# A change to a kernel

A Trainium2 kernel in raw Bass. Each change is traced through the code before it is run; then its result is given, and at the end why.

## The inputs

From the reference program:

~~~python
D_MODEL = 1024
BATCH = 1
SEQ = 2048
DEPTH = 1
CHUNK = 64
N_MIXERS = 2
N_POOL_LAYERS = (DEPTH + N_MIXERS - 1) // N_MIXERS
N_GLA_LAYERS = DEPTH // N_MIXERS
POOL_WIDTH = D_MODEL
POOL_WINDOWS = (2, 4, 8, 16)
POOL_GROUPS = len(POOL_WINDOWS)
POOL_GROUP_DIM = POOL_WIDTH // POOL_GROUPS
GLA_HEADS = 4
GLA_KEY_WIDTH = D_MODEL // 2
GLA_VALUE_WIDTH = D_MODEL
GLA_HEAD_K = GLA_KEY_WIDTH // GLA_HEADS
GLA_HEAD_V = GLA_VALUE_WIDTH // GLA_HEADS
GLA_GATE_RANK = 16
GLA_GATE_NORMALIZER = 16.0
GLA_IN_WIDTH = 2 * GLA_KEY_WIDTH + 2 * GLA_VALUE_WIDTH + GLA_GATE_RANK
RMS_EPS = 1e-6
GRID_W = 64
NA_W = D_MODEL // 2
NA_HEAD_DIM = 64
NA_HEADS = NA_W // NA_HEAD_DIM
NA_KH = 8
NA_KW = 16
ML_W = D_MODEL // 2
ML_HEADS = 4
ML_HEAD_DIM = ML_W // ML_HEADS
MIX_W = NA_W + ML_W
ML_CHUNK = 64
CONV_W = 5
EPS = 1e-6
IN_SPLITS = (NA_W,) * 4 + (ML_W,) * 5 + (ML_HEADS,) * 4
IN_W = 4 * NA_W + 5 * ML_W + 4 * ML_HEADS
_drawn_inputs = setup_inputs
def setup_inputs(seed=0):
    out = dict(first_inputs(seed))
    for name, value in second_inputs(seed + 1).items():
        if name != "x":
            out[name + "_2"] = value
    return out
def setup_inputs(seed=0):
    import zlib
    import numpy as np
    out = dict(_drawn_inputs(seed))
    spreads = {}
    factors = {'norm_w': 3.917,
     'pool_group_b': 5.295,
     'final_norm_w': 2.858,
     'b_ada_2': 4.042,
     'norm_w_2': 2.854,
     'conv_b_2': 64.0,
     'rpb_2': 8.0,
     'ml_norm_w_2': 3.64}
    for name, (base, spread) in spreads.items():
        noise = np.random.default_rng([zlib.crc32(name.encode()), seed]).standard_normal(out[name].shape)
        drawn = base * np.exp(spread * noise) if base else spread * noise
        out[name] = __import__('jax').numpy.asarray(drawn.astype(out[name].dtype))
    for name, factor in factors.items():
        out[name] = (out[name] * factor).astype(out[name].dtype)
    return out
~~~

## The kernel

This version passes the check below. Parts that the changes do not touch are left out, as marked.

~~~python
from contextlib import ExitStack
import concourse.bass as bass
from concourse import mybir
F32 = mybir.dt.float32
F32R = mybir.dt.float32r
ALU = mybir.AluOpType
ACT = mybir.ActivationFunctionType
P = 128
S = 2048
D = 1024
KT = D // P
NT = S // P
TB = 4
# ... lines 14 to 45 left out
    def sem(self, name, step=1, kind="engine"):
# ... lines 47 to 56 left out
    def dsem(self, name, kind="queue"):
        return self.sem(name, 16, kind)
    def dsems(self, name, n, kind="queue"):
# ... lines 60 to 70 left out
    def at(self, name, kb, shape, dt=F32):
        self.uid += 1
        return self.nc.alloc_sbuf_tensor_at(f"{name}_{self.uid}", list(shape), dt, offset=BASE + int(kb * 1024))
# ... lines 74 to 109 left out
class Norm:
    def __init__(self, k, hT, ident, mhalf, pairs):
        self.k, self.hT, self.ident, self.mhalf = k, hT, ident, mhalf
        self.tp = [pairs[m % 2 if m < 4 else 0] for m in range(NT)]
        early = [k.at(f"xe{i}", 96 + 4 * i, [P, D]) for i in range(4)]
        late = [k.at(f"xl{i}", (198, 202, 168)[i], [P, D]) for i in range(3)]
        self.x = [early[m % 4] if m < 12 else late[m % 3] for m in range(NT)]
        self.junk = [k.at("je", 112, [P, D]), k.at("jl", 172, [P, D])]
        self.st = k.at("nst", 206.78125, [P, NT, 3])
# ... lines 119 to 122 left out
    def load(self, e, w, m, place_read=None):
        if 4 <= m < 12:
            w.wait_ge(*self.turned.ge(2 * (m - 4) + 2))
        if m == 14:
            w.wait_ge(*place_read)
        if m == 15:
            w.wait_ge(*self.turned.ge(2 * 12 + 2))
        s, _ = self.x_in[m]
        e.dma_start(self.x[m][:], self.k.io["x"][0][m * P:(m + 1) * P, :]).then_inc(*s.inc())
    def square(self, e, w, m, place_read):
# ... lines 133 to 137 left out
        e.activation(self.junk[m >= 12][:], self.x[m][:], ACT.Square, accum_out=self.st[:, m, 0:1]).then_inc(*self.ssq.inc())
# ... lines 139 to 147 left out
    def stat(self, e, w, m):
        w.wait_ge(*self.ssq.ge(m + 1))
        e.tensor_scalar(self.st[:, m, 1:2], self.st[:, m, 0:1], 1.0 / D, EPS, ALU.mult, ALU.add).then_inc(*self.mean.inc())
# ... lines 151 to 160 left out
    def power(self, e, w, m):
        w.wait_ge(*self.mean.ge(m + 1))
        e.tensor_tensor(self.st[:, m, 2:3], self.st[:, m, 1:2], self.mhalf[:], ALU.pow).then_inc(*self.rstd.inc())
# ... lines 164 to 171 left out
class Mixer:
    def __init__(self, k, hT, banks, norm):
# ... lines 174 to 204 left out
        self.cols = [x for g in range(4) for x in (g * 256, g * 256 + P, D + g * 256, D + g * 256 + P)]
        self.order = [(4 * g + a, tb) for g in range(4) for tb in range(TB) for a in ((0, 1, 2, 3) if g else (2, 3, 0, 1))]
        self.rank = {u: u + 2 * KT if u < 2 else u + 2 * KT - 2 for u in range(16)}
        self.at = {x: n for n, x in enumerate(self.order)}
        self.bank = [n % 4 if n < 16 else (n - 16) % 5 for n in range(64)]
        self.pg = [banks[b] for b in self.bank]
        self.before = [max((p for p in range(n) if self.bank[p] == self.bank[n]), default=None) for n in range(64)]
# ... lines 212 to 231 left out
    def sp(self, e, out):
# ... lines 233 to 238 left out
        def gate_weights(g):
            w.wait_ge(*self.wp_full.ge(4 * g + 4))
            e.dma_start(self.rawg[:], self.win[:, :, D + g * 256:D + g * 256 + 256]).then_inc(*self.rawg_in.inc())
# ... lines 242 to 267 left out
        norm.load(e, w, 0)
        norm.load(e, w, 1)
        e.dma_start(self.nw[:], io["norm_w"][0].rearrange("(j p) -> p j", p=P), allow_slow_non_contiguous=True).then_inc(*self.nw_in.inc())
        e.dma_start(self.rawg[:, :, 0:P], self.win[:, :, D:D + P]).then_inc(*self.rawg_in.inc())
        e.dma_start(self.rawg[:, :, P:2 * P], self.win[:, :, D + P:D + 2 * P]).then_inc(*self.rawg2_in.inc())
        norm.load(e, w, 2)
        norm.load(e, w, 3)
        u_weights(0)
        group_w(0)
        for m in range(4, 8):
            norm.load(e, w, m)
# ... lines 279 to 281 left out
        for n, (u, tb) in enumerate(self.order):
            g, a = u // 4, u % 4
            if n < 8:
                norm.load(e, w, 8 + n, self.wp_full.ge(4))
# ... lines 286 to 300 left out
    def act(self, e, out):
# ... lines 302 to 314 left out
        def first_unit(a):
            w.wait_ge(*(self.rawg_in, self.rawg2_in)[a].ge(1))
            w.wait_ge(*self.nw_in.ge(1))
            for x in range(KT):
                e.activation(self.wu[2 + a][:, 0, x], self.rawg[:, x, a * P:(a + 1) * P], ACT.Copy,
                             scale=self.nw[:, x:x + 1]).then_inc(*self.w_hi.inc())
# ... lines 321 to 680 left out
class FirstOut:
    BANKS = (3, 4, 0, 1, 2, 5)
    def __init__(self, k, banks, mixer, ident, mhalf):
        self.k, self.mixer, self.ident, self.mhalf = k, mixer, ident, mhalf
        self.wv = k.io["pool_out_w"][0].rearrange("(k p) n -> p k n", p=P)
        self.pg, self.tp = [banks[i] for i in self.BANKS], banks[6:8]
        self.ws = [k.at(f"ws{i}", 32 * i, [P, 2, 4, D], F32R) for i in range(2)]
        self.ys = [k.at(f"ys{i}", 64 + 32 * i, [P, 2, KT, W], F32R) for i in range(2)]
        self.hr, self.xr = [k.at(f"hr{i}", 128 + 4 * i, [P, D]) for i in range(4)], k.at("xr", 144, [P, D])
        self.h1r = [k.at(f"h1{i}", 148 + 4 * i, [P, D]) for i in range(2)]
        self.A, self.B, self.fw, self.nw = k.at("A", 156, [P, D]), k.at("B", 168, [P, D]), k.at("fw", 172, [P, D]), k.at("onw", 184.25, [P, D])
        self.raw = [k.at(f"oraw{i}", 160 + 2 * i, [P, W]) for i in range(4)]
        self.tr = [k.at(f"tr{i}", 176 + 4 * i, [P, KT, P]) for i in range(2)]
        self.st = k.at("ost", 204, [P, NT, 6])
        self.raw_in, self.x_in, self.row_in = k.dsems("oraw_in", 4), k.dsem("ox_in"), k.dsem("row_in")
        self.hi, self.lo, self.full, self.added, self.scale = k.sem("o_hi"), k.sem("o_lo"), k.sem("o_full"), k.sem("added"), k.sem("scale")
# ... lines 697 to 704 left out
        self.before = {m: m - 5 for m in range(5, NT)}
    def split_to(self, n):
# ... lines 707 to 710 left out
        return self.ws[a // 4][:, 0, a % 4, sl], self.ws[a // 4][:, 1, a % 4, sl]
    def bank(self, m, c):
        return self.pg[(2 * m + c) % 6]
    def load(self, e, w, n):
        kind, a, b = self.jobs[n]
        if n >= 4:
            w.wait_ge(*self.lo.ge(n - 3))
        else:
            w.wait_ge(*self.mixer.w_lo.ge(30))
        if kind == "y":
            self.mixer.stored(w, b, a)
            src = self.k.yT[b * P:(b + 1) * P, a * W:(a + 1) * W]
        else:
            src = self.wv[:, a, b * W:(b + 1) * W]
        e.dma_start(self.raw[n % 4][:], src).then_inc(*self.raw_in[n % 4].inc())
# ... lines 726 to 739 left out
    def ahead_sp(self, e, w, n):
        for j in self.ahead[n]:
            self.load(e, w, j)
# ... lines 743 to 748 left out
    def sp(self, e, proj, gw):
        k, io, mixer = self.k, self.k.io, self.mixer
        w = Waits(e)
        def residual(m):
            if m:
                w.wait_ge(*self.added.ge(2 * m))
            e.dma_start(self.xr[:], io["x"][0][m * P:(m + 1) * P, :]).then_inc(*self.x_in.inc())
        w.wait_ge(*mixer.full.ge(64))
        residual(0)
        e.dma_start(self.A[:], k.mod[0, D:2 * D].partition_broadcast(P)).then_inc(*self.row_in.inc())
# ... lines 759 to 761 left out
        for n in self.later[0]:
            self.load(e, w, n)
        e.dma_start(self.B[:], k.mod[0, 0:D].partition_broadcast(P)).then_inc(*self.row_in.inc())
        e.dma_start(self.fw[:], io["final_norm_w"].partition_broadcast(P)).then_inc(*self.row_in.inc())
        for m in range(1, NT):
            for n in self.later[m]:
                self.load(e, w, n)
# ... lines 769 to 786 left out
    def turn_act(self, e, w, m):
        if m >= 2:
            w.wait_ge(*self.t_st[m % 2].ge(m // 2))
        elif m == 0:
            w.wait_ge(*self.scale.ge(1))
# ... lines 792 to 822 left out
    def add(self, e, w, m):
        for c in range(2):
# ... lines 825 to 829 left out
            e.tensor_tensor(self.hr[m % 4][:, sl], self.bank(m, c), self.xr[:, sl], ALU.add).then_inc(*self.added.inc())
    def average(self, e, w, m):
        w.wait_ge(*self.ssq.ge(m + 1))
        e.tensor_scalar(self.st[:, m, 1:2], self.st[:, m, 0:1], 1.0 / D, EPS, ALU.mult, ALU.add).then_inc(*self.mean.inc())
    def norm(self, e, w, m):
        w.wait_ge(*self.rstd.ge(m + 1))
        w.wait_ge(*self.row_in.ge(4))
        e.scalar_tensor_tensor(out=self.h1r[m % 2][:], in0=self.hr[m % 4][:], scalar=self.st[:, m, 2:3], in1=self.fw[:],
                               op0=ALU.mult, op1=ALU.mult).then_inc(*self.normed.inc())
    def average2(self, e, w, m):
        w.wait_ge(*self.ssq2.ge(m + 1))
        e.tensor_scalar(self.st[:, m, 4:5], self.st[:, m, 3:4], 1.0 / D, EPS, ALU.mult, ALU.add).then_inc(*self.mean2.inc())
    def modulate(self, e, w, m):
        w.wait_ge(*self.rstd2.ge(m + 1))
        w.wait_ge(*self.scale.ge(1))
        w.wait_ge(*self.normed.ge(m + 1))
        e.scalar_tensor_tensor(out=self.hr[m % 4][:], in0=self.h1r[m % 2][:], scalar=self.st[:, m, 5:6], in1=self.A[:],
                               op0=ALU.mult, op1=ALU.mult).then_inc(*self.scale.inc())
        w.wait_ge(*self.scale.last())
# ... lines 849 to 857 left out
    def dve(self, e, proj, gw):
        w = Waits(e)
        for m in range(NT):
            for n in self.later[m]:
                self.split_low(e, w, n)
            if m == 1:
                w.wait_ge(*self.row_in.ge(4))
                e.scalar_tensor_tensor(out=self.A[:], in0=self.A[:], scalar=1.0, in1=self.nw[:], op0=ALU.add, op1=ALU.mult).then_inc(*self.scale.inc())
# ... lines 866 to 883 left out
    def power(self, e, w, m):
        w.wait_ge(*self.mean.ge(m + 1))
        e.tensor_tensor(self.st[:, m, 2:3], self.st[:, m, 1:2], self.mhalf[:], ALU.pow).then_inc(*self.rstd.inc())
    def power2(self, e, w, m):
        w.wait_ge(*self.mean2.ge(m + 1))
        e.tensor_tensor(self.st[:, m, 5:6], self.st[:, m, 4:5], self.mhalf[:], ALU.pow).then_inc(*self.rstd2.inc())
# ... lines 890 to 926 left out
    def pe(self, e):
        mixer = self.mixer
        w = Waits(e)
        for m in range(NT):
# ... lines 931 to 941 left out
            for x in range(KT):
                w.wait_ge(*self.lo.ge(self.job[("y", m // 4, x)] + 1))
                w.wait_ge(*self.lo.ge(self.job[("w", x, 1)] + 1))
                for c in range(2):
                    sl = slice(c * W, (c + 1) * W)
                    t = mm3(e, self.bank(m, c), y[:, 0, x, o:o + P], y[:, 1, x, o:o + P],
                            self.ws[x // 4][:, 0, x % 4, sl], self.ws[x // 4][:, 1, x % 4, sl], x == 0, x == KT - 1)
# ... lines 949 to 952 left out
class GatedWeights:
    def __init__(self, k, out):
# ... lines 955 to 958 left out
        self.row = k.at("grow", 200, [P, D])
        self.row_in, self.raw_in, self.st = k.dsem("grow_in"), k.dsems("gw_in", 2), k.dsems("gw_st", 2, "pool")
# ... lines 961 to 966 left out
    def sp(self, e, w, m):
        k = self.k
        if m == 3:
# ... lines 970 to 972 left out
            e.dma_start(self.row[:], k.mod[0, 2 * D:3 * D].partition_broadcast(P)).then_inc(*self.row_in.inc())
# ... lines 974 to 1004 left out
PLAN = [("nz", 0), ("nz", 1), ("nz", 2), ("mk", 0), ("mk", 1), ("mk", 2), ("mk", 3), ("mq", 0), ("mq", 1), ("mq", 2),
# ... lines 1006 to 1008 left out
class Proj:
    FIRST = 5
    SLOT = (0, 1, 2, 3, 4, 0, 1, 2, 3, 0, 1, 2, 3, 4, 0, 1, 2, 3, 4, 0, 1, 2, 3, 4)
    BANKS = (0, 1, 2, 5, 3, 4, 6, 7)
    def __init__(self, k, banks, out, gw):
# ... lines 1014 to 1020 left out
        self.st = [k.at(f"st{i}", 184 + 2 * i, [P, W]) for i in range(2)]
# ... lines 1022 to 1035 left out
        work = [(PLAN[u][0], u, tb) for tb in range(TB) for u in range(self.FIRST)] + [("gates", 0, tb) for tb in range(TB)]
        for u in range(self.FIRST, len(PLAN)):
            name, j = PLAN[u]
            if name in ROW_BLOCKS:
                work += [(name, u, m) for m in range(NT) if j == 0]
            else:
                work += [(name, u, tb) for tb in range(TB)]
        self.work = work
        self.freed = {}
        for n, (name, u, tb) in enumerate(work):
# ... lines 1046 to 1049 left out
        self.prior = {u: max((x for x in range(u) if self.SLOT[x] == self.SLOT[u]), default=None) for u in range(len(PLAN))}
        jobs = [("h", 0, 0), ("h", 0, 1), ("h", 0, 2), ("h", 0, 3), ("w", 0)]
        self.early = {12: (0, 2), 13: (2, 4), 14: (4, 5)}
        self.ahead, self.after, nu = {}, {}, 5
        for n, (name, u, tb) in enumerate(work):
# ... lines 1055 to 1070 left out
            self.after[n] = (first, len(jobs))
# ... lines 1072 to 1076 left out
        for n, (name, u, tb) in enumerate(work):
# ... lines 1078 to 1083 left out
        for n, (name, u, tb) in enumerate(work):
# ... lines 1085 to 1088 left out
        self.mo0 = next(n for n, x in enumerate(work) if x[0] == "mo")
        self.row0 = [next(n for n, y in enumerate(work) if y[0] == x) for x in ROW_BLOCKS]
        self.mv0 = next(n for n, x in enumerate(work) if x[0] == "mv")
        self.g0 = g0 = self.mv0 - 1
        self.place = [n % 8 if n < g0 else (g0 + (n - g0) % 5) % 8 for n in range(len(work))]
# ... lines 1094 to 1100 left out
    def stored(self, i):
        return sum(1 for x in range(i % 2, i + 1, 2) if self.work[self.users[x]][0] != "nv")
    def v_stored(self, i):
        return sum((4, 6)[self.work[self.users[x]][2] % 2] for x in range(i % 2, i + 1, 2) if self.work[self.users[x]][0] == "nv")
    def stored_all(self, w, name):
        last = max(n for n, x in enumerate(self.work) if x[0] == name)
# ... lines 1107 to 1133 left out
    def load(self, e, w, n):
        j = self.jobs[n]
        if j[0] == "gates" or n in self.passing:
            return
        i = self.rawn[n]
        if i >= 2:
            w.wait_ge(*self.lo.ge(next(x for x, y in self.rawn.items() if y == i - 2) + 1))
        else:
            w.wait_ge(*self.out.lo.ge(48))
        r = self.raw[i % 2]
        if j[0] == "h":
            for m in range(4 * j[1], 4 * j[1] + 4):
                w.wait_ge(*self.out.t_st[m % 2].ge(m // 2 + 1))
            dst = r[:].rearrange("p k c -> p (k c)").rearrange("p (a t) -> p a t", a=2)
            src = self.hsrc[:, 2 * j[2]:2 * j[2] + 2, j[1] * W:(j[1] + 1) * W]
# ... lines 1149 to 1154 stand in the diff
            w.wait_ge(*self.lo.ge(self.job[("h", 1, x)] + 1))
        for m in range(4 * tb, 4 * tb + 4):
            w.wait_ge(*self.out.t_st[m % 2].ge(m // 2 + 1))
        src = self.hsrc[:, 2 * x:2 * x + 2, tb * W:(tb + 1) * W]
        e.dma_start(self.hraw[tb - 1][x][:], src).then_inc(*self.out.raw_in[x].inc())
# ... lines 1160 to 1196 left out
    def early_sp(self, e, w, m):
        for n in range(*self.early.get(m, (0, 0))):
            self.load(e, w, n)
        if m == 15:
            self.load(e, w, self.job[("w", 1)])
# ... lines 1202 to 1214 left out
    def sp(self, e, fast, states):
        k, io, out, work = self.k, self.k.io, self.out, self.work
        w = Waits(e)
        for n, (name, u, m) in enumerate(work):
            for x in range(*self.ahead[n]):
                if x != self.job[("w", 1)]:
                    self.load(e, w, x)
# ... lines 1222 to 1230 left out
                e.dma_start(self.br[:], io["b_in_2"][0, 6 * W:7 * W].partition_broadcast(P)).then_inc(*self.row_in.inc())
                e.dma_start(self.wgr[:], self.win[:, :, 36 * P:36 * P + 16]).then_inc(*self.wg_in.inc())
            for x, b in ((1, 2), (2, 7)):
                if n + 4 == self.row0[x]:
# ... lines 1235 to 1242 stand in the diff
        left, right = (2 if tb == 0 else 0), (W + 2 if tb == 3 else W)
        o0 = tb * W - 2 + left
        w.wait_ge(*self.conv_step.ge(5 * i + 5))
        e.activation(ca[:, left:right], ca[:, left:right], ACT.Silu).then_inc(*self.conv_out.inc())
        w.wait_ge(*self.conv_out.last())
        e.dma_start(self.k.s[name][j * P:(j + 1) * P, o0:o0 + right - left], ca[:, left:right]).then_inc(*self.ca_st[i % 2].inc())
    def values_store(self, e, w, n):
        k, m, i = self.k, self.work[n][2], self.stage[n]
# ... lines 1251 to 1273 left out
    def act(self, e, fast, states):
# ... lines 1275 to 1277 left out
        for n, (name, u, tb) in enumerate(self.work):
# ... lines 1279 to 1322 left out
            for x in range(*self.after[n]):
# ... lines 1324 to 1328 left out
    def dve(self, e, fast, states):
# ... lines 1330 to 1332 left out
        for n, (name, u, tb) in enumerate(self.work):
# ... lines 1334 to 1377 left out
            for x in range(*self.after[n]):
# ... lines 1379 to 1381 left out
    def pool(self, e, fast, states):
# ... lines 1383 to 1385 left out
        for n, (name, u, tb) in enumerate(self.work):
# ... lines 1387 to 1407 left out
    def read_out(self, w, n):
        name = self.work[n][0]
# ... lines 1410 to 1413 left out
        elif name == "gates":
            w.wait_ge(*self.gsum.ge(self.work[n][2] + 1))
        else:
            w.wait_ge(*self.evac.ge(self.evac_at[n]))
    def pe(self, e, states):
# ... lines 1419 to 1421 left out
        for n, (name, u, tb) in enumerate(self.work):
# ... lines 1423 to 1453 left out
class Fast:
    N, ND, OUTS, SLOTS = 84, 6, 48, 10
# ... lines 1456 to 1464 left out
    def __init__(self, k, proj, states):
        self.k, self.proj, self.states = k, proj, states
        self.ws = k.dram("wsum", (3, 3, KT // 2 * P, 2, P))
# ... lines 1468 to 1482 left out
        nw = len(proj.work)
        self.nw = nw
        last = proj.place[nw - 5:]
        self.pp, self.pq, self.pr = [proj.banks[b] for b in last[0:2]], [proj.banks[b] for b in last[2:4]], proj.banks[last[4]]
# ... lines 1487 to 1501 left out
        for j in range(self.N):
# ... lines 1503 to 1505 left out
        self.at = {14 * (o // 8) + self.OUT_AT[o % 8][0]: o for o in range(self.OUTS)}
# ... lines 1507 to 1563 left out
    def sums(self, n):
        if n < 9:
            b, x = divmod(n, 3)
            return self.ws[b, x], self.columns(b, (0, 0, 1)[x], 0), self.columns(b, (1, 0, 1)[x], 1)
# ... lines 1568 to 1597 left out
    def weights_load(self, e, w, j):
# ... lines 1599 to 1604 left out
        src = self.ws[self.BLOCKS.index(name), self.ADDED.index(i), :, j0 // 2, :].rearrange("(k p) c -> p k c", p=P)
# ... lines 1606 to 1617 left out
    def weights_high(self, e, w, j):
# ... lines 1619 to 1627 left out
        e.activation(self.t[j % self.SLOTS][:, 0], self.weights_source(j), ACT.Copy, scale=-1.0 if i in (6, 7) else 1.0).then_inc(*self.t_hi.inc())
# ... lines 1629 to 1710 left out
    def sp(self, e, att):
# ... lines 1712 to 1718 left out
        for j in range(self.N):
            n, p = divmod(j, 14)
            if j + self.SLOTS < self.N:
# ... lines 1722 to 1735 left out
    def act(self, e, att):
        w = Waits(e)
        self.weights_high(e, w, 4)
        for j in range(self.N):
# ... lines 1740 to 1746 stand in the diff
                w.wait_ge(*self.proj.row_step.ge(48))
                w.wait_ge(*self.o_z.ge(self.z_at[8 * (j // 14) - 1]))
                e.activation(self.part[q][:], self.pp[q], ACT.Copy).then_inc(*self.copied.inc())
            elif j in self.at:
# ... lines 1751 to 1753 left out
    def high(self, e, w, o):
# ... lines 1755 to 1762 left out
        if name == "mz":
            e.activation(hi[:], lo[:] if o % 8 >= 4 else ps, ACT.Silu, bias=self.bias(o)).then_inc(*self.o_hi.inc())
            w.wait_ge(*self.o_hi.last())
            e.activation(hi[:], hi[:], ACT.Copy, scale=self.proj.mw[:, j:j + 1]).then_inc(*self.o_mul.inc())
# ... lines 1767 to 1802 left out
    def dve(self, e, att):
        w = Waits(e)
        self.weights_sum(e, w, 5)
        for j in range(self.N):
            n, p = divmod(j, 14)
            i, q = self.SEQ[p]
# ... lines 1809 to 1815 stand in the diff
                pass
            elif i == 2:
                w.wait_ge(*self.full.ge(j + 1))
                w.wait_ge(*self.copied.ge(2 * n + q + 1))
                e.tensor_tensor(part[:], self.pq[q], part[:], ALU.subtract).then_inc(*self.w_out.inc())
            elif i == 1:
                w.wait_ge(*self.full.ge(j + 1))
                w.wait_ge(*self.w_out.ge(4 * n + q + 1))
                e.tensor_tensor(part[:], self.pr, part[:], ALU.add).then_inc(*self.w_out.inc())
            elif self.at[j] % 8 < 4:
# ... lines 1826 to 1833 stand in the diff
                self.weights_sum(e, w, j + 6)
            if j - 1 in self.late_x:
                self.tokens_low(e, w, *self.late_x[j - 1])
            if j == 37:
                self.tokens_difference(e, w, 1)
# ... lines 1839 to 1851 left out
            e.dma_start(k.s[name + "l"][rows, ts], lo[:]).then_inc(*self.o_st[o % 3].inc())
    def pool(self, e, att):
        w = Waits(e)
        for j in range(self.N):
            for o in (self.at.get(j - 1), self.at.get(j - 2)):
# ... lines 1857 to 1864 stand in the diff
        w = Waits(e)
# ... lines 1866 to 1872 stand in the diff
            elif i == 5:
                w.wait_ge(*self.o_z.ge(self.z_at[8 * n - 4 + q]))
            elif i == 2:
                w.wait_ge(*self.o_z.ge(self.z_at[8 * n - 2 + q]))
            elif i == 1:
# ... lines 1878 to 1893 left out
            ps = self.pr if i == 1 else (self.pp if i in (5, 3, 6) else self.pq)[q]
# ... lines 1895 to 1904 left out
class Attention:
    NP = 64
    def __init__(self, k, proj, fast, states, ident):
        self.k, self.proj, self.fast, self.states, self.ident = k, proj, fast, states, ident
        two = lambda name, a, b, shape, dt=F32: [k.at(f"{name}{i}", x, shape, dt) for i, x in enumerate((a, b))]
# ... lines 1910 to 1922 stand in the diff
        self.hd_in, self.z_in, self.vm_in, self.tab_in = k.dsems("hd_in", 2), k.dsems("z_in", 2), k.dsems("vm_in", 2), k.dsems("tab_in", 2)
        self.v_in, self.hd_0 = k.dsems("v_in", 4), k.dsem("hd_0")
        self.blocked, self.s_full, self.s_out = k.sem("blocked"), k.sem("as_full"), k.sem("s_out")
        self.raised, self.inverse, self.scaled = k.sem("raised"), k.sem("inverse"), k.sem("scaled")
# ... lines 1927 to 1931 left out
        self.due = {p: [] for p in range(self.NP + 3)}
# ... lines 1933 to 1942 left out
    def load(self, e, w, hp, j):
        k, b = self.k, hp % 2
        rows = slice(hp * P, (hp + 1) * P)
        if j[0] == "q":
            if hp >= 2:
                w.wait_ge(*self.s_full.ge(16 * (hp - 1)))
            cols = slice(j[2] * W, (j[2] + 1) * W)
            src = k.s[("nqh", "nql", "nkh", "nkl")[j[1]]][rows, cols]
            e.dma_start(self.hd[b][:, j[1], cols].bitcast(F32), src).then_inc(*(self.hd_in[b] if hp or j[2] else self.hd_0).inc())
        elif j[0] == "z":
            if hp >= 2:
                w.wait_ge(*self.o_out.ge(16 * (hp - 1)))
            cols = slice(j[1] * S // 2, (j[1] + 1) * S // 2)
            e.dma_start(self.zr[b][:, cols], k.s["nz"][rows, cols]).then_inc(*self.z_in[b].inc())
        elif j[0] == "v":
            if hp >= 2:
                w.wait_ge(*self.o_full.ge(16 * (hp - 1)))
            g = slice(4 * j[1], 4 * j[1] + 4)
            e.dma_start(self.vm[b][:, g], k.VM[hp, :, g]).then_inc(*self.vm_in[b].inc())
        else:
            if hp >= 2:
                w.wait_ge(*self.s_out.ge(32 * (hp - 1)))
                w.wait_ge(*self.blocked.ge(self.MASKS * (hp - 1)))
            r, y0 = slice(32 * j[1], 32 * j[1] + 32), 4 - j[1]
            for a in range(2):
                e.dma_start(self.tab[b][r, :, a, :],
                            k.Z[a, 2 * hp:2 * hp + 2, :, y0 * 40:(y0 + 12) * 40].rearrange("h c y -> c h y")).then_inc(*self.tab_in[b].inc())
    def values(self, e, w, p):
# ... lines 1971 to 1975 left out
        e.dma_start(self.vr[p % 4][0:32 * nb, :], src).then_inc(*self.v_in[p % 4].inc())
    def early_sp(self, e, w, m):
        proj, fast = self.proj, self.fast
        if m in (72, 74):
            fast.stored(w, 32)
            w.wait_ge(*fast.full.ge(m))
            for j in self.jobs:
                if j[0] == "q" and j[2] < 2 and j[1] // 2 == (m - 72) // 2:
                    self.load(e, w, 0, j)
        if m == 74:
            fast.weighed(w)
            for j in self.jobs:
                if j[0] == "t":
                    self.load(e, w, 0, j)
            fast.stored(w, 40)
            for j in self.jobs:
                if j[0] == "q" and j[2] >= 2:
                    self.load(e, w, 0, j)
        if m == 78:
# ... lines 1995 to 1997 left out
            for x in range(2):
                for j in self.jobs:
                    if j[0] == "vz"[x]:
                        self.load(e, w, 0, j)
# ... lines 2002 to 2004 left out
    def sp(self, e, w, tail):
        proj, states = self.proj, self.states
        w.wait_ge(*self.fast.full.ge(self.fast.N))
# ... lines 2008 to 2014 left out
        for p in range(self.NP + 3):
            if p + 2 < self.NP:
                self.values(e, w, p + 2)
            for hp, j in self.due[p]:
                self.load(e, w, hp, j)
# ... lines 2020 to 2022 left out
        self.scores(e, w, 1)
    def first_dve(self, e, w):
        self.lower(e, w, 0)
        self.lower(e, w, 1)
# ... lines 2027 to 2034 stand in the diff
            w.wait_ge(*self.s_out.ge(n + 1))
            if n >= 8:
                w.wait_ge(*self.pt_full.ge(n - 7))
            e.activation(self.pr[n % 8][:, 0:N], self.sr[n % 4][:, 0:N], ACT.Exp, bias=self.st[:, n, 0:1], scale=-1.0,
                         accum_out=self.st[:, n, 1:2]).then_inc(*self.raised.inc())
    def act(self, e, w, tail):
        for p in range(self.NP + 3):
            if 2 <= p < self.NP:
                self.raise_e(e, w, p)
            q = p - 2
            if 0 <= q < self.NP:
                n, N = 2 * q + 1, (self.blocks(q) + 1) * P
# ... lines 2047 to 2051 left out
                e.activation(self.ptr[n % 4][:, 0:N], self.pT[1][:, 0:N], ACT.Copy).then_inc(*self.pt_act.inc())
            tail.early_act(e, w, p)
            q = p - 3
            if 0 <= q < self.NP and q % 2:
# ... lines 2056 to 2058 left out
    def lower(self, e, w, p):
# ... lines 2060 to 2062 left out
        N = nk * 40
# ... lines 2064 to 2068 left out
        for hh in range(2):
# ... lines 2070 to 2073 left out
            e.tensor_tensor_reduce(out=self.sr[n % 4][:, 0:N], in0=self.pS[n % 4][:, 0:N], in1=tab[:, hh, a, 40 * u0:40 * u0 + N],
                                   scale=-0.125, scalar=3.0e38, op0=ALU.add, op1=ALU.min,
                                   accum_out=self.st[:, n, 0:1]).then_inc(*self.s_out.inc())
    def invert(self, e, w, q):
        w.wait_ge(*self.raised.ge(2 * q + 2))
        e.reciprocal(self.st[:, 2 * q:2 * q + 2, 2], self.st[:, 2 * q:2 * q + 2, 1]).then_inc(*self.inverse.inc())
# ... lines 2080 to 2086 stand in the diff
            tail.between_dve(e, w, p)
            q = p - 2
            if 0 <= q < self.NP:
                n, N = 2 * q, (self.blocks(q) + 1) * P
                if q == 0:
# ... lines 2092 to 2095 left out
                e.tensor_copy(self.ptr[n % 4][:, 0:N], self.pT[0][:, 0:N]).then_inc(*self.pt_dve.inc())
            q = p - 3
            if 0 <= q < self.NP:
# ... lines 2099 to 2129 left out
    def scale(self, e, w, q):
        N = self.window(q)[1] * 40
        w.wait_ge(*self.inverse.ge(q + 1))
        w.wait_ge(*self.blocked.last())
        nb = self.blocks(q)
        for n in (2 * q, 2 * q + 1):
            rows = self.pr[n % 8][:, 0:N].rearrange("p (b c) -> p b c", b=nb)
            e.tensor_scalar(rows[:, :, 0:P], rows[:, :, 0:P], self.st[:, n, 2:3], 1.0, ALU.mult, ALU.mult).then_inc(*self.scaled.inc())
            e.tensor_scalar(self.er[n % 8][:, 0:32 * nb].rearrange("p (b c) -> p b c", b=nb), rows[:, :, P:160], self.st[:, n, 2:3], 1.0,
                            ALU.mult, ALU.mult).then_inc(*self.scaled.inc())
    def pool(self, e, w, tail):
# ... lines 2141 to 2147 stand in the diff
        hp, i, a = self.pairs[p]
        ks, nk = self.window(p)
        k0, N = (0, 24)[a], nk * 40
        b = self.hd[hp % 2]
        if hp == 0:
# ... lines 2153 to 2161 left out
        for x, (q, kk) in enumerate(((0, 2), (0, 3), (1, 2))):
            for hh in range(2):
                r = slice(64 * hh, 64 * hh + 64)
                keys = b[r, kk, :].rearrange("p (r c) -> p r c", c=64)[:, ks:ks + nk, k0:k0 + 40]
                t = e.matmul(self.pS[(2 * p + hh) % 4][:, 0:N], b[r, q, (2 * i + a) * P:(2 * i + a + 1) * P], keys,
                             start=x == 0, stop=x == 2)
        t.then_inc(*self.s_full.inc())
    def pe(self, e, w, tail):
        for p in range(self.NP + 3):
            if 1 <= p and p + 1 < self.NP:
                self.scores(e, w, p + 1)
            q = p - 2
            if 0 <= q < self.NP:
# ... lines 2175 to 2177 left out
                for x in range(2):
                    n = 2 * q + x
                    probs = self.pr[n % 8]
# ... lines 2181 to 2187 left out
            if 0 <= q < self.NP:
# ... lines 2189 to 2196 left out
                for j in range(nb + 1):
                    for hh in range(2):
                        d = slice(64 * hh, 64 * hh + 64)
                        r = slice(0, P) if j < nb else slice(0, 32 * nb)
                        v = self.vm[hp % 2][:, g0 + j, a, d] if j < nb else self.vr[q % 4][r, d]
# ... lines 2202 to 2204 left out
class Gates:
# ... lines 2206 to 2222 left out
    def act(self, e, w, step):
        X, L = self.X, self.L
        if step == 1:
# ... lines 2226 to 2228 left out
            e.activation(X["em"][:], X["w"][:], ACT.Exp, scale=-1.0).then_inc(*self.pre.inc())
# ... lines 2230 to 2285 left out
            e.tensor_tensor(X["I"][:], X["nN"][:], X["b"][:], ALU.subtract).then_inc(*v.inc())
# ... lines 2287 to 2327 left out
class States:
# ... lines 2329 to 2343 left out
    def at(self, s):
        return (NT - 1 - s, 1, s) if s < NT else (s - NT, 0, s - 1)
# ... lines 2346 to 2389 left out
    def act(self, e, w, n):
        self.g.act(e, w, n - self.g0)
        s = n - self.s0
        if 0 <= s < NT:
# ... lines 2394 to 2397 left out
            e.activation(self.kT[:].rearrange("p h d -> p (h d)"), self.pT, ACT.Copy, scale=P ** -0.5).then_inc(*self.kt_out.inc())
# ... lines 2399 to 2462 left out
            for h in range(4):
                t = e.transpose(self.pT[:, h * P:(h + 1) * P], self.kC[:, h, :], self.ident[:])
            t.then_inc(*self.turned.inc())
class Tail:
# ... lines 2467 to 2476 stand in the diff
        self.CC = at2("CC", 176, 96, [P, 2, 4, P + 1])
        self.eb = [at2("eb0", 32, 34, [P, 4, P]), at2("eb1", 8, 10, [P, 4, P])]
# ... lines 2479 to 2485 stand in the diff
        b = att.last
        self.pX, self.pB, self.pA = b[2], b[4], b[7]
        assert att.numbers[1] == att.numbers[0] + 1
        self.pN = k.spread(att.numbers[0], 2)
# ... lines 2490 to 2503 left out
    def early_sp(self, e, w, p):
        k, att = self.k, self.att
        for x in self.due.get(p, ()):
# ... lines 2507 to 2510 left out
            for y in range(2):
                e.dma_start(self.ws[x][:, y].bitcast(F32), k.wg[y, x]).then_inc(*self.w_in.inc())
# ... lines 2513 to 2552 left out
    def early_pool(self, e, w, p):
        if p == 22:
            for d in range(2):
                s = 1 if d == 0 else -1
                e.memset(self.mask[:, d, :], 0.0).then_inc(*self.const.inc())
                w.wait_ge(*self.const.last())
                e.affine_select(out=self.mask[:, d, :], in_=self.mask[:, d, :], compare_op=ALU.is_ge, fill=NEG, base=0,
                                pattern=[[s, P]], channel_multiplier=-s).then_inc(*self.const.inc())
            e.memset(self.mhalf[:], -0.5).then_inc(*self.const.inc())
# ... lines 2562 to 2566 left out
        if p == 64:
# ... lines 2568 to 2570 left out
            self.invert(e, w, 0)
# ... lines 2572 to 2628 left out
    def x_load(self, e, w, m):
# ... lines 2630 to 2633 left out
        e.dma_start(self.xr[m % 2][:], self.k.h[m * P:(m + 1) * P, :]).then_inc(*self.x_in[m % 2].inc())
# ... lines 2635 to 2643 left out
    def mask_in(self, e, w, c, d):
# ... lines 2645 to 2647 left out
        e.tensor_tensor(self.eb[c % 2][d][:], self.nb[c % 2][:, d], self.mask[:, d:d + 1, :].to_broadcast([P, 4, P]),
# ... lines 2649 to 2744 left out
    def invert(self, e, w, c):
        w.wait_ge(*self.mom.ge(9 * c + 9))
        e.tensor_tensor(self.rs[:, c, :], self.rs[:, c, :], self.mhalf[:], ALU.pow).then_inc(*self.power.inc())
        w.wait_ge(*self.power.last())
        e.tensor_tensor(self.mb[:, c, :], self.mv[:, c, :, 0], self.rs[:, c, :], ALU.mult).then_inc(*self.power.inc())
        w.wait_ge(*self.power.last())
        e.tensor_scalar(self.mb[:, c, :], self.mb[:, c, :], -1.0, 1.0, ALU.mult, ALU.mult).then_inc(*self.power.inc())
    def normalise(self, e, w, c):
        b = self.hb[c % 2]
        w.wait_ge(*self.power.ge(3 * c + 3))
        for h in range(4):
            e.activation(b[:, h, :], b[:, h, :], ACT.Identity, bias=self.mb[:, c, h:h + 1], scale=self.rs[:, c, h:h + 1]).then_inc(*self.normal.inc())
# ... lines 2757 to 2790 left out
    def product_n(self, e, w, m, c):
# ... lines 2792 to 2799 left out
        for x in range(4):
            mm3(e, self.po[n % 3], hi[:, x], lo[:, x], self.ws[x][:, 0, sl], self.ws[x][:, 1, sl], x == 0, False)
    def product_m(self, e, w, m, c):
        n, sl = 2 * m + c, slice(c * W, (c + 1) * W)
        w.wait_ge(*self.m_lo.ge(m + 1))
        for x in range(4):
            t = mm3(e, self.po[n % 3], self.ym[:, 0, x], self.ym[:, 1, x], self.ws[4 + x][:, 0, sl], self.ws[4 + x][:, 1, sl], False, x == 3)
        t.then_inc(*self.full.inc())
    def add(self, e, w, m, c):
# ... lines 2809 to 2813 left out
        e.tensor_tensor(self.hr[m % 4][:, sl], self.po[n % 3], self.xr[m % 2][:, sl], ALU.add).then_inc(*self.added.inc())
    def square(self, e, w, m):
        w.wait_ge(*self.added.ge(2 * m + 2))
        w.wait_ge(*self.ssq.last())
        e.activation(self.junk[:], self.hr[m % 4][:], ACT.Square, accum_out=self.st[:, m, 0:1]).then_inc(*self.ssq.inc())
    def average(self, e, w, m):
        w.wait_ge(*self.ssq.ge(m + 1))
        e.tensor_scalar(self.st[:, m, 1:2], self.st[:, m, 0:1], 1.0 / D, EPS, ALU.mult, ALU.add).then_inc(*self.mean.inc())
    def root(self, e, w, m):
        w.wait_ge(*self.mean.ge(m + 1))
        e.tensor_tensor(self.st[:, m, 2:3], self.st[:, m, 1:2], self.mhalf[:, 0:1], ALU.pow).then_inc(*self.rstd.inc())
    def norm(self, e, w, m):
# ... lines 2826 to 2828 left out
        e.scalar_tensor_tensor(out=hr[:], in0=hr[:], scalar=self.st[:, m, 2:3], in1=self.fw[:], op0=ALU.mult, op1=ALU.mult).then_inc(*self.normed.inc())
    def sp(self, e, w):
        att = self.att
# ... lines 2832 to 2843 left out
        e.dma_start(self.fw[:], self.k.io["final_norm_w_2"].partition_broadcast(P)).then_inc(*self.row_in.inc())
# ... lines 2845 to 2906 left out
    def pool(self, e, w):
        w.wait_ge(*self.att.o_full.ge(64))
        e.memset(self.v1[1][:, :, P:P + 1], 1.0).then_inc(*self.const.inc())
        for r in range(NT + 1):
# ... lines 2911 to 2915 left out
            if 1 <= r < NT:
                self.gate(e, w, r)
                self.invert(e, w, r)
        self.root(e, w, NT - 1)
    def pe(self, e, w):
        att = self.att
# ... lines 2922 to 2939 left out
def whole(k):
    k.gates_out = [k.at(n, 204.75 + 0.5 * i, [P, 8, NT]) for i, n in enumerate(("wT", "uT", "eT", "mpB", "dcB"))]
    with ExitStack() as ctx:
# ... lines 2943 to 2945 left out
        ident, mhalf = k.at("ident", 207.3125, [P, P]), k.at("mhalf", 206.75, [P, 1])
        const = k.sem("const")
        first = len(k.used)
        norm = Norm(k, hT, ident, mhalf, ((banks[4], banks[7]), (banks[5], banks[6])))
        mixer = Mixer(k, hT, banks, norm)
        over = [x for x in k.used[first:] if x not in (mixer.full, mixer.y_step)]
        out = FirstOut(k, banks, mixer, ident, mhalf)
# ... lines 2953 to 2956 left out
        with k.nc.Block() as block:
# ... lines 2958 to 2966 left out
            def pool(e):
                w = Waits(e)
                make_identity(e, ident, const)
                e.memset(mhalf[:], -0.5).then_inc(*const.inc())
# ... lines 2971 to 3023 left out
def program(nc, io, out):
    k = Kernel(nc, io, out)
    k.yT = k.dram("yT", (D, S))
    k.mod = k.dram("mod", (1, 3 * D))
    k.h = k.dram("h", (S, D))
    k.hT2 = k.dram("hT2", (D, S))
# ... lines 3030 to 3036 left out
    k.wg = k.dram("wg", (2, KT, P, D))
# ... lines 3038 to 3047 left out
def kernel(**inputs):
# ... lines 3049 to 3053 left out
    for name in _INS:
        a = np.ascontiguousarray(inputs[name])
        arrays[f"in_{name}"] = a
        io[name] = nc.dram_tensor(f"in_{name}", a.shape, mybir.dt.from_np(a.dtype), kind="ExternalInput").ap()
    out = nc.dram_tensor("out", (1, S, D), F32, kind="ExternalOutput").ap()
# ... lines 3059 to 3061 left out
~~~

## The check

Each version is built for the chip and then run in the instruction-level simulator with its race detector on. The run must end, and the outputs must be finite and agree with the reference within bounds. A version can fail by a data race, a semaphore race, a deadlock, NaN or inf, wrong values, a read of memory that it has not written, or a refusal by the build. The simulator fills memory that was never written with NaN and refuses most reads of bytes that still belong to an earlier tile.

## Change 1, to the kernel above

~~~diff
--- before.py
+++ after.py
@@ -1149,6 +1149,9 @@
         else:
             dst, src = r[:], self.win[:, :, self.cols[j[1]]:self.cols[j[1]] + P]
         e.dma_start(dst, src).then_inc(*self.raw_in[i % 2].inc())
+    def loads_at(self, n):
+        at = self.row0[0] + 12
+        return [y for y in ([n] if n < at else range(at, at + 3) if n == at else [n + 2]) if y < len(self.work)]
     def pass_load(self, e, w, tb, x):
         w.wait_ge(*self.out.full.ge(NT))
         if tb == 2:
@@ -1235,8 +1238,9 @@
                     w.wait_ge(*self.row_step.ge(NT * x))
                     e.dma_start(self.br[:], io["b_in_2"][0, b * W:(b + 1) * W].partition_broadcast(P)).then_inc(*self.row_in.inc())
             states.sp(e, w, n + 1)
-            for x in range(*self.after[n]):
-                self.load(e, w, x)
+            for y in self.loads_at(n):
+                for x in range(*self.after[y]):
+                    self.load(e, w, x)
     def conv_end(self, e, w, n):
         name, u, tb = self.work[n]
         i, j, ca = self.convs[n], PLAN[u][1], self.ca[self.convs[n] % 2]
@@ -1740,7 +1744,7 @@
             i, q = self.SEQ[j % 14]
             if j + 5 < self.N:
                 self.weights_high(e, w, j + 5)
-            if j == self.N - 2:
+            if j == self.N - 4:
                 att.first_act(e, w)
             if i == 5:
                 w.wait_ge(*self.full.ge(j + 1))
@@ -1809,7 +1813,7 @@
             before = self.at.get(j - 1)
             if before is not None and before % 8 >= 4:
                 self.low(e, w, before)
-            if j == self.N - 2:
+            if j == self.N - 4:
                 att.first_dve(e, w)
             part = self.part[q]
             if i == 5:
@@ -1826,8 +1830,8 @@
                 self.low(e, w, self.at[j])
             else:
                 self.summed(e, w, self.at[j])
-            if j == self.N - 2:
-                att.invert(e, w, 0)
+            if self.N - 3 <= j < self.N - 1:
+                att.invert(e, w, j - self.N + 3)
             if j + 4 < self.N:
                 self.weights_low(e, w, j + 4)
             if j + 6 < self.N:
@@ -1857,8 +1861,8 @@
                 if o is not None and (o % 8 < 4) == (o == self.at.get(j - 1)):
                     self.store(e, w, o)
             att.early_pool(e, w, j)
-            if j == self.N - 2:
-                att.first_pool(e, w)
+            if self.N - 3 <= j < self.N - 1:
+                att.scale(e, w, j - self.N + 3)
         self.store(e, w, self.OUTS - 2)
         self.store(e, w, self.OUTS - 1)
     def pe(self, e, att):
@@ -1866,7 +1870,7 @@
         for j in range(self.N):
             n, p = divmod(j, 14)
             i, q = self.SEQ[p]
-            if j == self.N - 2:
+            if j == self.N - 4:
                 att.first_pe(e, w)
             if n == 0 and i in (5, 2):
                 self.proj.read_out(w, self.nw - 5 + (0 if i == 5 else 2) + q)
@@ -1910,13 +1914,13 @@
         self.hd, self.zr = two("hd", 64, 0, [P, 4, S], F32R), two("z", 32, 168, [P, S])
         self.tab, self.mid = two("tab", 120, 184.125, [P, 2, 2, 480]), two("mid", 135.5, 96, [P, 2, 2, 480])
         self.vm = two("vm", 40, 143, [P, 8, 2, P])
-        self.vr = [k.at(f"v{i}", 199.25 + 0.5 * i, [96, P]) for i in range(4)]
+        self.vr = [k.at(f"v{i}", 199.625 + 0.5 * i, [96, P]) for i in range(4)]
         self.sr = [k.at(f"s{i}", 48 + 1.875 * i, [P, 480]) for i in range(4)]
         self.yr = [k.at(f"y{i}", 55.5 + i, [P, 256]) for i in range(2)]
-        self.pr = [k.at(f"p{i}", (191.625 if i < 4 else 96) + 1.875 * i, [P, 480]) for i in range(8)]
+        self.pr = [k.at(f"p{i}", (127.75 if i < 4 else 96) + 1.875 * i, [P, 480]) for i in range(8)]
         self.er = [k.at(f"e{i}", 57.5 + 0.375 * i, [P, 96]) for i in range(8)]
         self.ptr = [k.at(f"pt{i}", 111 + 2 * i, [P, W]) for i in range(4)]
-        self.st = k.at("ast", 201.25, [P, 128, 3])
+        self.st = k.at("ast", 201.625, [P, 128, 3])
         places = proj.reserved + fast.places
         self.numbers, self.last = [proj.BANKS[i] for i in places], [proj.banks[i] for i in places]
         self.pS, self.pT, self.pO = self.last[0:4], self.last[4:6], self.last[6]
@@ -2027,8 +2031,6 @@
     def first_act(self, e, w):
         self.raise_e(e, w, 0)
         self.raise_e(e, w, 1)
-    def first_pool(self, e, w):
-        self.scale(e, w, 0)
     def raise_e(self, e, w, p):
         N = self.window(p)[1] * 40
         for n in (2 * p, 2 * p + 1):
@@ -2080,7 +2082,7 @@
     def dve(self, e, w, tail):
         for p in range(self.NP + 3):
             q = p - 1
-            if 1 <= q < self.NP:
+            if 2 <= q < self.NP:
                 self.invert(e, w, q)
             if 2 <= p < self.NP:
                 self.lower(e, w, p)
@@ -2141,7 +2143,7 @@
         for p in range(self.NP + 3):
             if 9 <= p % 16 < 13 and p // 16 < 3:
                 self.block(e, w, p // 16 + 1, p % 16 - 9)
-            if 1 <= p - 1 < self.NP:
+            if 2 <= p - 1 < self.NP:
                 self.scale(e, w, p - 1)
             tail.early_pool(e, w, p)
     def scores(self, e, w, p):
@@ -2467,10 +2469,10 @@
     def __init__(self, k, att, ident):
         self.k, self.att, self.ident = k, att, ident
         at2 = lambda name, a, b, shape, dt=F32: [k.at(f"{name}{i}", x, shape, dt) for i, x in enumerate((a, b))]
-        self.ws = [k.at(f"tws{x}", (151, 159, 64, 72, 80, 88, 128, 40)[x], [P, 2, D], F32R) for x in range(KT)]
-        self.fw = k.at("tfw", 188.25, [P, D])
+        self.ws = [k.at(f"tws{x}", (151, 159, 64, 72, 80, 88, 191.625, 40)[x], [P, 2, D], F32R) for x in range(KT)]
+        self.fw = k.at("tfw", 128, [P, D])
         self.raw = at2("traw", 121, 116, [P, W])
-        self.mask, self.mhalf = k.at("mask", 203.0625, [P, 2, P]), k.at("tmhalf", 203, [P, 4])
+        self.mask, self.mhalf = k.at("mask", 203.1875, [P, 2, P]), k.at("tmhalf", 203.125, [P, 4])
         self.kC = at2("kC", 136, 0, [P, 4, 2 * P])
         self.q, self.o, self.z = at2("q", 38, 22, [P, 4, P]), at2("o", 140, 26, [P, 4, P]), at2("mz", 125, 28, [P, 4, P])
         self.nb, self.v1 = at2("nb", 180.0625, 4, [P, 2, 4, P]), at2("v1", 61.5, 100.03125, [P, 4, P + 1])
@@ -2479,7 +2481,7 @@
         self.ib = [at2("ib0", 12, 36, [P, 4, P]), at2("ib1", 14, 16, [P, 4, P])]
         self.hb, self.yb, self.ym = at2("hb", 18, 20, [P, 4, P]), k.at("yb", 24, [P, 4, P]), k.at("ym", 48, [P, 2, 4, P], F32R)
         self.yn = [[k.at(f"yn{i}{x}", ((119, 123), (172, 174))[i][x], [P, 4, P], F32R) for x in range(2)] for i in range(2)]
-        self.xr, self.junk = at2("txr", 192.25, 196.25, [P, D]), k.at("junk", 168, [P, D])
+        self.xr, self.junk = at2("txr", 132, 57.5, [P, D]), k.at("junk", 168, [P, D])
         self.hr = [k.at(f"thr{i}", (104, 108, 112, 184.25)[i], [P, D]) for i in range(4)]
         self.rd, self.bn, self.mv = k.at("rd", 52, [P, NT, 2, 4]), k.at("bn", 52.5, [P, NT, 4, 6]), k.at("mv", 54, [P, NT, 4, 2])
         self.rs, self.mb, self.st = k.at("rs", 54.5, [P, NT, 4]), k.at("mb", 54.75, [P, NT, 4]), k.at("tst", 55, [P, NT, 3])
~~~

### Trace

**Step 1. The hunks in order.**
- `loads_at(n)`: a new list of the steps whose `after` jobs SP loads at step n.
- `Proj.sp` loops over it.
- Fast ACT, DVE and PE: `first_*` move from j = 82 to j = 80 (N = 84).
- Fast DVE: `invert(0)` and `invert(1)` at j = 81 and 82. Fast Pool: `scale(0)` and `scale(1)` at the same j; `first_pool` goes.
- Attention: `vr` at 199.625, `pr[0:4]` at 127.75, `st` at 201.625.
- Attention DVE and Pool loops start `invert` and `scale` at q = 2.
- Tail: `ws[6]` 191.625, `fw` 128, `mask` 203.1875, `mhalf` 203.125, `xr` 132 and 57.5.

**Step 2. Does `loads_at` keep every job once?**
Let at = `row0[0] + 12`. For n < at the list is [n]; at n = at it is at, at+1, at+2; at n = at+1 it is at+3. At the last n, n+2 fails `y < len(self.work)`. Every y appears once, in rising order.

**Step 3. Can early loading close a cycle on SP?**
A load waits `self.lo.ge(... i - 2 ... + 1)`, the DVE split of the raw two places back. The split stays in DVE's own `after` loop. SP at n now may wait for DVE progress near n+2, while `states.sp(e, w, n + 1)` has issued state loads only through n+1. The cycle would need three raw jobs inside that short span, or a nonempty `ahead[n + 1]` hopped over by `after[n + 2]`. The lines that fill `ahead` and `after` are left out. Row blocks last 16 steps each and the printed ring has two raws, so sparse jobs are plausible. No printed line shows a cycle.

**Step 4. The raw buffer contents.**
The overwrite of `raw[i % 2]` is still behind the split that finishes with raw i-2. Issuing the DMA sooner does not weaken that wait. The counts on `raw_in[i % 2]` keep their order if the job order is kept.

**Step 5. PE at j = 80.**
`first_pe` writes scores 0 to 3 into `pS[0..3]`. These are `proj.reserved` plus `fast.places`; Fast holds five banks, so three are reserved and `pS[3]` is one of Fast's. Is it idle with matmuls 80 to 83 still ahead? The printed choice is `self.pr if i == 1`, otherwise pp or pq. DVE's i = 1 adds to `part` after the i = 2 result of its own q (`w_out.ge(4 * n + q + 1)`). The final stores after the loop are outputs 46 and 47, which fits outputs 44 to 47 at j = 80 to 83, all in pp and pq. So `pr` is the bank idle by then. Which bank `fast.places` names first, and the `if hp == 0` waits, are left out. This is a real residual risk: a pp or pq bank would be reused after the scores.

**Step 6. Inputs of the early scores.**
The q loads are issued by SP at m = 72 and 74, behind `fast.full.ge(m)` and `stored(w, 32)` and `stored(w, 40)`. Those need outputs up to 39, from group 4, whose last j is 69. None of them needs PE past 74, so PE at 80 can be fed. `tab` is loaded at m = 74. The place of block 0 in `early_pool` is left out; if it came after j = 80 DVE could stall on it, but nothing printed puts it there.

**Step 7. Engine cycle through j = 80 to 82.**
PE issues the scores before matmul 80. DVE runs `low` of output 79's slot, if any, then `lower`; ACT's `raise_e` waits `s_out.ge(1..4)`. The weights for j = 80 to 83 were split already: ACT's `j + 5 < N` ends at 78 and DVE's `j + 4` ends at 79. At 81 DVE's `invert(0)` waits raised 2, from ACT at 80. Pool's `scale(0)` waits inverse 1. At 82 the numbers are raised 4 and inverse 2. No circle.

**Step 8. Does Pool's wait hold back an output store that DVE needs?**
With the three `o_st` slots, output 47 at j = 83 needs the store of 44. An output with `% 8 >= 4` made at 80 is stored at Pool j = 82, before `scale(1)`. Pool at 81 waits only for DVE's 81 and for its own `blocked.last()`. Output 46 needs 43, stored earlier. This closes.

**Step 9. Counts in Attention.**
`inverse` gets q = 0 and 1 in Fast, then q = 2 at p = 3. `scaled` likewise: `2 <= p - 1`. Old q = 1 is skipped in both loops, and `raise_e` and `lower` already start at p = 2. No duplicate and no gap. `scale` still waits `inverse.ge(q + 1)`, which the Trainium skill's GPSIMD reference requires of a cross-engine dependency.

**Step 10. New places in Attention, in KiB.**
`tab[0]` is 7680 B: 120 to 127.5. `pr[0:4]`: 127.75 to 135.25. `mid[0]`: 135.5 to 143. `vr`: 199.625 to 201.625. `st` is 1536 B: 201.625 to 203.125. `mhalf` is 16 B from 203.125, ending before 203.1875; `mask` ends at 204.1875, below 204.75. No overlaps. Whether a Fast weight slot or staging buffer still covers 127.75 to 135.25, or `sr` or `er` at j = 80, rests on omitted places.

**Step 11. Tail.**
`ws[6]` is 8 KiB: 191.625 to 199.625, between `tab[1]`'s end and `vr[0]`. It is now clear of `pr`, so an early load during Attention stays harmless. `fw` 128 to 132 lies on `pr[0..2]`; the old `fw` began inside `tab[1]` and reached `pr[0]`. `xr[0]` 132 to 136 meets `pr[2..3]` and the head of `mid[0]`. `mid[0]` serves even hp; the last masks are hp 3's. `kC[0]` begins at 136. `xr[1]` 57.5 to 61.5 lies on `er` (to 60.5) and ends where `v1[0]` starts. The x loads' waits are left out; the old `xr[1]` covered `pr[2..3]` and `vr[0..1]`, whose last readers are PE's transposes and the final products, so a wait fit for `vr` comes after `er` is consumed too.

**Step 12. Operand legality.**
Pool's `scale` touches SBUF only (`pr`, `er`, `st`). DVE's `lower` has one PSUM tensor, `pS`. No new kind of instruction appears.

**Step 13. Weighing.**
The counts, the loop cover, the addresses and the engine order all close. The riskiest access is the early score write into `pS[3]` at j = 80, followed by the early write of `pr` at 127.75; step 5's use of `pr` only for i = 1 and the gap between `tab[0]` and `mid[0]` favour both. A race there would be the first failure if one exists, with an SP stall second. The forecast is a pass.

Verdict before the run: it passes the check (chance of passing: 68 in 100).

### Result

The version passed the check. It also gave the right result on a Trainium2 chip.

## Why change 1 passed

A near version failed with a data race:

~~~text
RaceCondition: Single-core race (core 0)
WRITE(p0_377_6497) without proper synchronization with prior op WRITE(tws6_430_14039) that updates raw_in_67 to 368, but this WRITE only waited on raw_in_67 >= 288. The prior op is SDMA packets on HWDGE queue of SP (qSPDynamicHW) engines 0,1,2,3,4,5,6,7,8,9,10,11,12,13,14,15 (#586 on engine 0).
Prior Instruction I-14335 :  SP DMACopy out=[dt.float32@tws6_430_14039_set:[[2048, 128], [1, 1024]]] in=[dt.float32@wg_set+786432:[[1024, 128], [1, 1024]]] queue=qSPDynamicHW mode=Copy oob_is_err=True cce_op=AluOpType.bypass single_packet=False ant_dge_precooked=True  update:S[raw_in_67]+=16
[cut]
~~~

From that version to this one:

~~~diff
--- before.py
+++ after.py
@@ -1915,5 +1915,5 @@
         self.tab, self.mid = two("tab", 120, 184.125, [P, 2, 2, 480]), two("mid", 135.5, 96, [P, 2, 2, 480])
         self.vm = two("vm", 40, 143, [P, 8, 2, P])
-        self.vr = [k.at(f"v{i}", 199.25 + 0.5 * i, [96, P]) for i in range(4)]
+        self.vr = [k.at(f"v{i}", 199.625 + 0.5 * i, [96, P]) for i in range(4)]
         self.sr = [k.at(f"s{i}", 48 + 1.875 * i, [P, 480]) for i in range(4)]
         self.yr = [k.at(f"y{i}", 55.5 + i, [P, 256]) for i in range(2)]
@@ -1921,5 +1921,5 @@
         self.er = [k.at(f"e{i}", 57.5 + 0.375 * i, [P, 96]) for i in range(8)]
         self.ptr = [k.at(f"pt{i}", 111 + 2 * i, [P, W]) for i in range(4)]
-        self.st = k.at("ast", 201.25, [P, 128, 3])
+        self.st = k.at("ast", 201.625, [P, 128, 3])
         places = proj.reserved + fast.places
         self.numbers, self.last = [proj.BANKS[i] for i in places], [proj.banks[i] for i in places]
@@ -2470,8 +2470,8 @@
         self.k, self.att, self.ident = k, att, ident
         at2 = lambda name, a, b, shape, dt=F32: [k.at(f"{name}{i}", x, shape, dt) for i, x in enumerate((a, b))]
-        self.ws = [k.at(f"tws{x}", (151, 159, 64, 72, 80, 88, 128, 40)[x], [P, 2, D], F32R) for x in range(KT)]
-        self.fw = k.at("tfw", 188.25, [P, D])
+        self.ws = [k.at(f"tws{x}", (151, 159, 64, 72, 80, 88, 191.625, 40)[x], [P, 2, D], F32R) for x in range(KT)]
+        self.fw = k.at("tfw", 128, [P, D])
         self.raw = at2("traw", 121, 116, [P, W])
-        self.mask, self.mhalf = k.at("mask", 203.0625, [P, 2, P]), k.at("tmhalf", 203, [P, 4])
+        self.mask, self.mhalf = k.at("mask", 203.1875, [P, 2, P]), k.at("tmhalf", 203.125, [P, 4])
         self.kC = at2("kC", 136, 0, [P, 4, 2 * P])
         self.q, self.o, self.z = at2("q", 38, 22, [P, 4, P]), at2("o", 140, 26, [P, 4, P]), at2("mz", 125, 28, [P, 4, P])
@@ -2482,5 +2482,5 @@
         self.hb, self.yb, self.ym = at2("hb", 18, 20, [P, 4, P]), k.at("yb", 24, [P, 4, P]), k.at("ym", 48, [P, 2, 4, P], F32R)
         self.yn = [[k.at(f"yn{i}{x}", ((119, 123), (172, 174))[i][x], [P, 4, P], F32R) for x in range(2)] for i in range(2)]
-        self.xr, self.junk = at2("txr", 192.25, 196.25, [P, D]), k.at("junk", 168, [P, D])
+        self.xr, self.junk = at2("txr", 132, 57.5, [P, D]), k.at("junk", 168, [P, D])
         self.hr = [k.at(f"thr{i}", (104, 108, 112, 184.25)[i], [P, D]) for i in range(4)]
         self.rd, self.bn, self.mv = k.at("rd", 52, [P, NT, 2, 4]), k.at("bn", 52.5, [P, NT, 4, 6]), k.at("mv", 54, [P, NT, 4, 2])
~~~

The place most easily broken is `pr[0:4]` at its new home, 127.75 to 135.25 KiB. `raise_e` writes `self.pr[n % 8]` through the whole attention loop, so p0 is rewritten every fourth pair. The tail's output weights are prefetched in that loop, by `early_sp`. In the near version `ws[6]` was still at 128 to 136, on top of those four buffers.

Its message shows this: a write to p0 had only waited for `raw_in_67 >= 288`, while the load of tws6 raises that semaphore to 368, five DMAs further. The message's cut leaves out which instruction wrote p0. The rule is the checker's, from the message: a write needs a wait that covers the earlier DMA write of the same bytes. The DMA page agrees: only the full completion count shows that the data landed.

The passing version puts `ws[6]` at 191.625 to 199.625. That range starts where `tab[1]` ends (184.125 + 7.5) and stops where the moved `vr` starts. `vr` ends at 201.625, `st` at 203.125, and `mhalf` and `mask` follow. `fw` (128) and `xr[0]` (132) take the `pr` range instead; `fw` is loaded in `Tail.sp`, and the waits of the x loads are not printed. The old `xr` pair, 192.25 to 200.25, would have lain on the new `ws[6]`, so it moved too.

The trace in hindsight. The deciding step is 11: `ws[6]` is "now clear of `pr`, so an early load during Attention stays harmless", which is exactly the near version's fault. Step 10's byte sums hold on recount. Step 13 ranks `pS[3]` first, while the near run shows the prefetched weights over `pr` to be the sharper risk. Steps 3, 5, 6, 10 and 11 lean on left-out lines: the job tables, `SEQ` and `fast.places`, the block place, Fast's buffers, the x-load waits. The pass settles those doubts for this build: no SP cycle, no bank or buffer race in the simulator. The result on the chip was right as well.

To carry over. When a ring buffer that is written throughout a phase moves to a new address, list every later-phase tensor on those bytes and check which are prefetched inside that phase, then add up the ranges of all tensors shifted to make room.
